# A change to a kernel

A Trainium2 kernel in raw Bass. Each change is traced through the code before it is run; then its result is given, and at the end why.

## The inputs

From the reference program:

~~~python
D_MODEL = 1024
BATCH = 1
SEQ = 512
DEPTH = 1
CHUNK = 64
QBLK = 128
ATT_HEADS = 16
ATT_HEAD_DIM = 64
ATT_WIDTH = ATT_HEADS * ATT_HEAD_DIM
POOL_WINDOWS = (2, 4, 8, 16)
POOL_GROUPS = len(POOL_WINDOWS)
POOL_WIDTH = D_MODEL
POOL_GROUP_DIM = POOL_WIDTH // POOL_GROUPS
SSM_EXPAND = 2
SSM_INNER = SSM_EXPAND * D_MODEL
SSM_HEAD_DIM = 64
SSM_HEADS = SSM_INNER // SSM_HEAD_DIM
SSM_GROUPS = 4
SSM_HEADS_PER_GROUP = SSM_HEADS // SSM_GROUPS
SSM_STATE = 128
SSM_CONV = 4
SSM_CONV_DIM = SSM_INNER + 2 * SSM_GROUPS * SSM_STATE
N_BRANCHES = 3
N_EXPERTS = 16
N_EXPERT_GROUPS = 4
EXPERTS_PER_GROUP = N_EXPERTS // N_EXPERT_GROUPS
TOP_K = 2
EXPERT_DFF = 512
MOE_BLOCK = 256
DEEPNORM_ALPHA = (2 * DEPTH) ** 0.25
DEEPNORM_BETA = (8 * DEPTH) ** -0.25
LN_EPS = 1e-5
RMS_EPS = 1e-6
IN_SPLITS = (ATT_WIDTH, ATT_WIDTH, ATT_WIDTH, ATT_HEADS, POOL_WIDTH,
             SSM_INNER, SSM_CONV_DIM, SSM_HEADS, N_BRANCHES * D_MODEL)
IN_WIDTH = sum(IN_SPLITS)
DEPTH_2 = 2
def setup_inputs(seed=0):
    out = dict(first_inputs(seed))
    for name, value in second_inputs(seed + 1).items():
        if name != "x":
            out[name + "_2"] = value
    return out
def setup_inputs(seed=0):
    import zlib
    import numpy as np
    out = dict(_drawn_inputs(seed))
    spreads = {}
    factors = {'b_forget': 44.68,
     'pool_scale': 3.384,
     'conv_b': 8.0,
     'd_skip': 6.687,
     'ssm_norm_w': 3.836,
     'b_ada': 2.943,
     'ln_ffn_b': 2.697,
     'mla_q_norm_2': 8.0,
     'mla_kv_norm_2': 8.0,
     'ssm_log_dt_2': 61.976,
     'ssm_a_re_2': 64.0,
     'ssm_a_im_2': 55.736,
     'ssm_b_re_2': 64.0,
     'ssm_b_im_2': 64.0,
     'ssm_c_re_2': 64.0,
     'ssm_c_im_2': 64.0,
     'ssm_b_glu_2': 64.0,
     'mlp_b1_2': 8.0,
     'mlp_b2_2': 6.092,
     'mod_mix_b_2': 8.0,
     'mod_ffn_b_2': 5.072,
     'ln_mix_b_2': 3.735,
     'ln_ffn_b_2': 3.889}
    for name, (base, spread) in spreads.items():
        noise = np.random.default_rng([zlib.crc32(name.encode()), seed]).standard_normal(out[name].shape)
        drawn = base * np.exp(spread * noise) if base else spread * noise
        out[name] = __import__('jax').numpy.asarray(drawn.astype(out[name].dtype))
    for name, factor in factors.items():
        out[name] = (out[name] * factor).astype(out[name].dtype)
    return out
~~~

## The kernel

This version passes the check below. Parts that the changes do not touch are left out, as marked.

~~~python
from contextlib import ExitStack, contextmanager
import math
import concourse.bass as bass
from concourse import mybir
F32 = mybir.dt.float32
I32 = mybir.dt.int32
F32R = mybir.dt.float32r
ALU = mybir.AluOpType
ACT = mybir.ActivationFunctionType
AX = mybir.AxisListType
P = 128
D = 1024
KD = D // P
T = 512
TB = T // P
STRIP = 512
FT = STRIP // P
HALF = STRIP // 2
HT = HALF // P
HEADS, HD = 16, 64
# ... lines 21 to 38 left out
NE, EG, DFF = 16, 4, 512
KE = DFF // P
# ... lines 41 to 45 left out
MLA_HEADS, NOPE, ROPE, VD = 8, 128, 64, 128
QL, KVL = 256, 128
GC, STATE = 16, 64
# ... lines 49 to 72 left out
    at, places = 0, {}
    for name, rows in VECTORS:
# ... lines 75 to 92 left out
class Kernel:
    def __init__(self, nc, stack, ins):
        self.nc, self.stack, self.ins = nc, stack, ins
# ... lines 96 to 104 left out
        self.ps = stack.enter_context(nc.psum_tensor("banks", [P, 8, 512], F32))
    def sb(self, name, shape, dt=F32, stack=None):
        row = 4 * math.prod(shape[1:])
        return (stack or self.stack).enter_context(self.nc.sbuf_tensor(name, shape, dt, align_bytes=ALIGN if row >= ALIGN else 32))
# ... lines 109 to 116 left out
    def clear(self, sp):
        for x in self.finished:
            sp.sem_clear(x)
        for x, n in self.primed:
            sp.sem_inc(x, n)
def constant_tiles(k):
    places, groups = vector_places()
    k.places = places
    k.ident = k.sb("ident", [P, P])
    k.ones = k.sb("ones", [P, P])
    k.future_mask = k.sb("future_mask", [P, P])
# ... lines 128 to 131 left out
    k.silu_c = k.sb("silu_c", [P, 2, KD])
    k.mod = k.sb("mod", [P, 48 + 4 * 24])
    k.x = k.sb("x", [P, KD, T])
# ... lines 135 to 141 stand in the diff
    ps, places, w_in, w_ada = k.ps, k.places, k.ins["w_in"][0], k.ins["w_ada"][0]
    groups = vector_places()[1]
    rows_of = {"conv_w": "k (j p) -> (k j) p", "ssm_a_re_2": "(two j) s -> j two s", "ssm_a_im_2": "(two j) s -> j two s"}
    HK = KD // 2
    STRIPS, WHOLE = 4, 2
    ADDED = tuple(st for st in range(STRIPS) if st != WHOLE)
    QK, QS = 2, 4
    with k.stage("opening", "rows_zeroed", "first_rows", "rows_loaded", *(f"x_loaded{b}" for b in range(TB)), "pool_step", "consts_ready",
                 "first_turned", "params_turned", "params_copied", "block_turned", "x_copied", "summed", "mean_ready", "squared", "log_done",
                 "root_done", "scaled", "n_turned", "n_copied", "exp_done", "silu_step", "silu_done", *(f"strip{n}" for n in range(2 * STRIPS)),
                 "vec_step", "acc_done", "whole_done", "cols_summed", "mod_step", "forget_loaded", "w_high", "w_low", "h_act", "h_dve",
                 "h_high", "h_low", "products_done") as (block, s, sb):
        rows = sb("rows", [P, groups, P])
# ... lines 155 to 159 left out
        f_raw, f_parts = sb("f_raw", [P, KD, P]), sb("f_parts", [P, 2, KD, P], F32R)
# ... lines 161 to 168 left out
        def load_rows(eng, names, sem):
            for name in names:
# ... lines 171 to 176 left out
                dst = rows[at % P:at % P + n, at // P, :]
                if name in ("ssm_a_re_2", "ssm_a_im_2"):
                    dst = dst.rearrange("j (two s) -> j two s", two=2)
# ... lines 180 to 182 left out
        def _(sp):
# ... lines 184 to 188 left out
            for n in range(2 * STRIPS):
                src = columns(w_ada[n % 2 * HK * P:(n % 2 + 1) * HK * P, :], n // 2 * STRIP)
# ... lines 191 to 322 left out
        def _(dve):
# ... lines 324 to 331 left out
            def matvec(n):
                st = ADDED[n]
# ... lines 334 to 345 left out
            def modulation():
                b, first, then = places["b_ada"][0], FT * WHOLE, FT * (WHOLE + 1)
                mod, bias = k.mod[:, 0:2 * KD], k.cols[:, b:b + 2 * KD]
# ... lines 349 to 355 left out
            def low(n):
                dve.wait_ge(s["w_high"], n + 1)
                raw, w = (f_raw[:], f_parts) if n == 0 else (k.qkv_raw[:, 0, n - 1], qkv[:, n - 1])
                dve.tensor_tensor(w[:, 1], raw, w[:, 0].bitcast(F32), ALU.subtract).then_inc(s["w_low"], 1)
# ... lines 360 to 394 left out
def strip(k, slot, kt=KD):
# ... lines 396 to 405 left out
        rows = lambda w, first: [columns(w[first:first + D, :], n * HALF, HALF) for n in range(o)]
# ... lines 407 to 427 left out
    def low(self, dve, n):
        dve.wait_ge(self.high_done, n + 1)
        dve.tensor_tensor(self.parts[:, n % 2, 1], raw_half(self.k, n), self.parts[:, n % 2, 0].bitcast(F32), ALU.subtract).then_inc(self.low_done, 1)
# ... lines 431 to 453 left out
    def __init__(self, k, s, sb, parts=None):
# ... lines 455 to 459 left out
    def load(self, sp, n, src, base=0):
# ... lines 461 to 473 left out
    def low(self, dve, n, base=0):
        s = self.s
        dve.wait_ge(s["high_done"], base + n + 1)
        dve.tensor_tensor(self.parts[:, n % 2, 1], self.raw(n), self.parts[:, n % 2, 0].bitcast(F32),
                          ALU.subtract).then_inc(s["low_done"], 1)
# ... lines 479 to 491 left out
    def __init__(self, k, block, s, sb, w, x=None, then=None, x_parts=None, ahead=None, parts=None):
# ... lines 493 to 536 left out
def scan_softmax(k, s, units, scores, p_tiles, pt_tiles, values, nmax, rsum, rinv):
    ps, n_units = k.ps, len(units)
# ... lines 539 to 579 left out
            dve.tensor_reduce(nmax[:, n:n + 1], ps[:, n % 3, 0:(b + 1) * P], AX.X, ALU.max, negate=True).then_inc(s["max_done"], 1)
# ... lines 581 to 585 left out
            dve.tensor_scalar(row, row, rinv[:, n:n + 1], None, ALU.mult).then_inc(s["probs_done"], 1)
# ... lines 587 to 592 left out
    def scalar(act, i):
        base = n_units * i
        def exponent(n):
            b = units[n][1]
            act.wait_ge(s["max_done"], base + n + 1)
            if n >= 3:
                act.wait_ge(s["turned"], base + n - 2)
            act.activation(p_tiles[:, n % 3, 0:(b + 1) * P], ps[:, n % 3, 0:(b + 1) * P], ACT.Exp, bias=nmax[:, n:n + 1],
                           accum_out=rsum[:, n:n + 1]).then_inc(s["exp_done"], 1)
        def copy_turned(n):
            b = units[n][1]
            act.wait_ge(s["turned"], base + n + 1)
            if n >= 2:
                act.wait_ge(s["weighed"], 1 + base + n - 1)
            act.activation(pt_tiles[:, n % 2, 0:(b + 1) * P], ps[:, 3 + n % 2, 0:(b + 1) * P], ACT.Copy).then_inc(s["turned_copied"], 1)
# ... lines 608 to 613 left out
SOFTMAX = ("scores_done", "exp_done", "probs_done", "turned", "turned_copied", "weighed", "max_done", "soft_step", "o_copied")
def attention_stage(k, o, scratch, parts, halves):
    ps, w_in = k.ps, k.ins["w_in"][0]
    pairs, duals = HEADS // 2, TB
    UNITS = 2 * duals
# ... lines 619 to 639 stand in the diff
            def load_mod(m):
                i, j = m // MOD_HALVES, m % MOD_HALVES
                layer, strip_no = i // (pairs // 2), i % (pairs // 2) * MOD_STRIPS + j // 2
                rows = slice(j % 2 * MOD_KD * P, (j % 2 + 1) * MOD_KD * P)
                w = mod_matrices[strip_no // (3 * D // STRIP)][layer][rows, :]
# ... lines 645 to 666 stand in the diff
                    if i == pairs - 1 and j == 0:
# ... lines 668 to 675 stand in the diff
        def _(pe):
            def project(i, j, first, last):
                bank = (4, 5, 7)[j] if i == 0 else 7
                if first == 0:
                    pe.wait_ge(s["w_low"], 3 * i + j + 1)
                    if i > 0 and j == 0:
                        pe.wait_ge(s["v_copied"], i)
                    elif i > 0:
                        pe.wait_ge(s["proj_copied"], 3 * i + j)
# ... lines 685 to 688 left out
                if last == KD:
                    mm.then_inc(s["proj_done"], 1)
            def turn_values(i):
                pe.wait_ge(s["proj_copied"], 3 * i + 3)
                for b in range(TB):
                    mm = pe.transpose(ps[:, 7, b * P:(b + 1) * P], vt[:, b * P:(b + 1) * P], k.ident[:])
# ... lines 695 to 718 stand in the diff
            def weigh(i, b):
                if b == 0:
                    pe.wait_ge(s["v_copied"], i + 1)
                    if i > 0:
                        pe.wait_ge(s["o_copied"], i)
                pe.wait_ge(s["turned_copied"], UNITS * i + 2 * b + 2)
                for kb in range(b + 1):
                    for hh in range(2):
                        rows = slice(hh * HD, (hh + 1) * HD)
                        mm = pe.matmul(ps[rows, 6, b * P:(b + 1) * P], v[:, i % 2, kb, rows], pt_tiles[:, hh, kb * P:(kb + 1) * P],
                                       start=(kb == 0), stop=(kb == b))
# ... lines 730 to 743 stand in the diff
                    if b + 1 < duals:
                        scores(i, b + 1)
                    elif i + 1 < pairs:
                        scores(i + 1, 0)
                    if i + 1 < pairs:
                        if b < 3:
                            project(i + 1, b, 0, KD // 2)
                        else:
                            turn_values(i + 1)
                    if i > 0 and b == 1:
                        pe.wait_ge(s["mod_copied"], i)
                    turn(i, b)
# ... lines 756 to 763 stand in the diff
                act.wait_ge(k.qkv_loaded[i % 2], 48 * (i // 2 + 1))
                if i > 0:
                    act.wait_ge(s["proj_done"], 3 * (i - 1) + j + 1)
                act.activation(parts[:, j, 0], raw[:, i % 2, j], ACT.Copy).then_inc(s["w_high"], 1)
            def evict(i, j):
                act.wait_ge(s["proj_done"], 3 * i + j + 1)
                dst = (qt[:, i % 2, :], kt[:, i % 2, :], vt)[j]
                src = ps[:, (4, 5, 7)[j] if i == 0 else 7, :]
                act.activation(dst, src, ACT.Copy, scale=-HD ** -0.5 if j == 0 else 1.0).then_inc(s["proj_copied"], 1)
# ... lines 773 to 775 left out
            def exponent(i, b):
                for hh in range(2):
                    unit, n = UNITS * i + 2 * b + hh, (b + 1) * P
                    act.wait_ge(s["max_done"], unit + 1)
                    if unit >= 4:
                        act.wait_ge(s["turned"], unit - 3)
                    at = unit % UNITS
                    act.activation(p_tiles[:, unit % 4, 0:n], ps[:, unit % 4, 0:n], ACT.Exp, bias=nmax[:, at:at + 1], scale=-1.0,
                                   accum_out=rsum[:, at:at + 1]).then_inc(s["exp_done"], 1)
            def copy_turned(i, b):
                for hh in range(2):
                    unit, n = UNITS * i + 2 * b + hh, (b + 1) * P
                    act.wait_ge(s["turned"], unit + 1)
# ... lines 789 to 808 stand in the diff
            copy_values(0)
            exponent(0, 0)
            for i in range(pairs):
                for b in range(duals):
                    if b + 1 < duals:
                        exponent(i, b + 1)
# ... lines 815 to 827 stand in the diff
            def low(i, j):
                dve.wait_ge(s["w_high"], 3 * i + j + 1)
                dve.tensor_tensor(parts[:, j, 1], raw[:, i % 2, j], parts[:, j, 0].bitcast(F32), ALU.subtract).then_inc(s["w_low"], 1)
            def row_max(i, b):
                n = (b + 1) * P
# ... lines 833 to 842 stand in the diff
                for hh in range(2):
                    unit = UNITS * i + 2 * b + hh
                    at = unit % UNITS
                    dve.wait_ge(s["exp_done"], unit + 1)
                    dve.reciprocal(rinv[:, at:at + 1], rsum[:, at:at + 1]).then_inc(s["inv_done"], 1)
                for hh in range(2):
                    unit = UNITS * i + 2 * b + hh
                    at = unit % UNITS
                    dve.wait_ge(s["inv_done"], unit + 1)
                    row = p_tiles[:, unit % 4, 0:n]
                    dve.tensor_scalar(row, row, rinv[:, at:at + 1], None, ALU.mult).then_inc(s["probs_done"], 1)
# ... lines 854 to 857 left out
            def matvec(i, first, last):
                for n in range(first, last):
                    j, kk = n // MOD_KD, n % KD
                    m = MOD_HALVES * i + j
                    acc, w, by = mod_sum[:, i % 2, j // 2], mod_w[m % MOD_SLOTS][:, kk % MOD_KD, :], k.silu_c[:, 1, kk:kk + 1]
                    if kk % MOD_KD == 0:
                        dve.wait_ge(s[f"mod_loaded{m % MOD_SLOTS}"], 16 * (m // MOD_SLOTS + 1))
                    if kk == 0:
                        if i >= 2:
                            dve.wait_ge(s["mod_summed"], i - 1)
                        ins = dve.tensor_scalar(acc, w, by, None, ALU.mult)
                    else:
                        ins = dve.scalar_tensor_tensor(out=acc, in0=w, scalar=by, in1=acc, op0=ALU.mult, op1=ALU.add)
                    if kk % MOD_KD < MOD_KD - 1:
                        mod_step(ins)
# ... lines 873 to 878 stand in the diff
            forget(dve.tensor_scalar(f_v, ps[0:HEADS, 0, :], bias[:], None, ALU.add))
# ... lines 880 to 889 stand in the diff
                for b in range(duals):
                    if b + 1 < duals:
                        row_max(i, b + 1)
                    elif i + 1 < pairs:
# ... lines 894 to 897 left out
                    if i + 2 < pairs and b >= 1:
                        low(i + 2, b - 1)
                    matvec(i, per * b, per * (b + 1))
            copy_out(pairs - 1)
        @block.gpsimd
        def _(pool):
            pool.wait_ge(s["mod_copied"], pairs)
            for j, bias in enumerate(("mod_mix_b_2", "mod_ffn_b_2")):
                at, b = 48 + 48 * j, k.places[bias][0]
                pool.tensor_tensor(k.mod[:, at:at + 48], k.mod[:, at:at + 48], k.cols[:, b:b + 48], ALU.add).then_inc(s["mod_out"], 1)
            pool.wait_ge(s["mod_out"], 2)
            for first in range(48 + KD, 48 + 96, 3 * KD):
                pool.tensor_scalar(k.mod[:, first:first + 2 * KD], k.mod[:, first:first + 2 * KD], 1.0, None, ALU.add).then_inc(s["mod_out"], 1)
# ... lines 911 to 918 left out
def ssm_column(t):
    kind, i, c = ssm_tiles()[t]
# ... lines 921 to 927 left out
        self.at = 0
# ... lines 929 to 934 left out
def ssm_stage(k, ys, halves, plain):
    ps = k.ps
    H, NH = R_SSM, G_SSM * R_SSM
    NC = NC_SSM
# ... lines 939 to 951 left out
    with k.stage("ssm", "w_high", "w_low", "tile_done", "u_copied", "conv_step", "conv_done",
# ... lines 953 to 959 left out
        at = (RAWS + 2) * KD * P
# ... lines 961 to 976 left out
        dt, acs, e, t1, t2, ones = (xbc[1][0:NH, n, :] for n in range(NC))
        acs_parts = sb("acs_parts", [NH, 2, T], F32R)
        pick = sb("pick", [NH, NH], F32R)
        dt_bias, a_log, d_col = k.dt_bias, k.a_log, k.d_col
        at = NC * T + T + CONV
# ... lines 982 to 1168 left out
        def _(act):
# ... lines 1170 to 1249 left out
            for i in range(G_SSM):
# ... lines 1251 to 1256 left out
                if i == 0:
# ... lines 1258 to 1262 left out
                    turned = ps[:, 5, 0:2 * TB * NH].rearrange("p (j c h) -> p j c h", j=2, c=TB)
# ... lines 1264 to 1299 left out
            def low(t):
                if t < TILES:
                    dve.wait_ge(s["w_high"], t + 1)
                    dve.tensor_tensor(parts[:, t % SPLITS, 1], raw[:, t % RAWS], parts[:, t % SPLITS, 0].bitcast(F32),
                                      ALU.subtract).then_inc(s["w_low"], 1)
# ... lines 1305 to 1487 left out
ADA_FIRST, ADA_STRIPS = 4, 8
class LaterStrips:
# ... lines 1490 to 1494 left out
    def load(self, sp, n):
# ... lines 1496 to 1498 left out
        src = columns(self.w[n % 2 * HK * P:(n % 2 + 1) * HK * P, :], (ADA_FIRST + n // 2) * STRIP)
# ... lines 1500 to 1522 left out
        bank = (KD - 1, 0)[half]
        for st in range(n):
# ... lines 1525 to 1531 left out
        at = ADA_FIRST * FT + n * half
# ... lines 1533 to 1535 left out
        at, n = ADA_FIRST * FT, ADA_STRIPS * FT
# ... lines 1537 to 1542 left out
    ps = k.ps
# ... lines 1544 to 1620 left out
            def low(phase):
                for kk in range(KD):
                    dve.wait_ge(s["x_high"], KD * (phase - 1) + kk + 1)
                    dve.tensor_tensor(parts[:, 1, kk], x[:, (phase - 1) * KD + kk, :], parts[:, 0, kk].bitcast(F32),
                                      ALU.subtract).then_inc(s["x_low"], 1)
# ... lines 1626 to 1648 left out
def pool_stage(k, halves, pooled, merged):
    ps = k.ps
# ... lines 1651 to 1654 left out
    with k.stage("pool", "zeroed", "zeros_ready", "counted", "copied", "vec_step", "windowed", "w_loaded", "gate_ready", "tile_done",
# ... lines 1656 to 1732 left out
        def _(dve):
            step = Steps(dve, s["vec_step"])
            def window_means(n):
                for c in tiles(n):
                    g = c // gk
                    dve.wait_ge(s["copied"], c + 1)
                    src, bufs = u[:, c, :], (a, b)
                    for j in range(g + 1):
                        dst = bufs[j % 2]
                        step(dve.tensor_tensor(dst[:, PAD:], src[:, PAD:], src[:, PAD - 2 ** j:PAD + T - 2 ** j], ALU.add))
                        src = dst[:, :]
# ... lines 1744 to 1768 left out
    ps = k.ps
# ... lines 1770 to 1857 left out
ONE, SHIFT, BIAS, WIDE = NE, NE + 1, 2 * NE + 1, 2 * NE + 2
# ... lines 1859 to 1862 left out
        at = (k.nc.sbuf_top - self.ROOM) // ALIGN * ALIGN
        self.wide = k.nc.alloc_sbuf_tensor_at("router_wide", [P, KD, WIDE], F32, offset=at)
# ... lines 1865 to 1869 left out
        k, at = self.k, self.k.places["ln_mix_b"][0]
# ... lines 1871 to 1878 left out
class Experts:
# ... lines 1880 to 1887 left out
        self.rows = k.rows.rearrange("(p n) d -> p n d", p=P)
# ... lines 1889 to 1905 left out
    def load(self, sp, n, h, e=None):
# ... lines 1907 to 1910 left out
        if h < 4:
            src = w.rearrange("e (p k) n -> p (e k) n", p=P)[:, h % 2 * KE:(h % 2 + 1) * KE, :]
        else:
            src = w.rearrange("e (k p) n -> p (e k) n", p=P)[:, :, h % 2 * STRIP:(h % 2 + 1) * STRIP]
# ... lines 1915 to 1924 left out
    def low(self, dve, n, h):
        dve.wait_ge(self.high_done, self.done[n, h])
        dve.tensor_tensor(self.low_part(h), self.raw(h), self.high_part(h).bitcast(F32), ALU.subtract).then_inc(self.low_done, 1)
# ... lines 1928 to 1934 left out
def routing_stage(k, m, mod_rows, router):
    ps = k.ps
# ... lines 1937 to 1940 left out
    with k.stage("routing", "consts_ready", "centred", "x_copied", "x_kept", "n_ready", "rows_ready", "rows_loaded", "wide_loaded", "scaled", "x_ready", "y_turned",
# ... lines 1942 to 1945 left out
        wide, const = router.wide, sb("const", [P, WIDE])
# ... lines 1947 to 1960 left out
        earlier, later = sb("earlier", [P, P]), sb("later", [P, EG, EG])
        number, back = sb("number", [P, NE]), sb("back", [P, NE])
        spill_no = sb("spill_no", [1, SPILL])
        ones = sb("one_each", [P, NE])
        cnt, over, end, late = (sb(n, [P, NE]) for n in ("cnt", "over", "end", "late"))
        passed_by, pos, q, slot, low, cmp = (sb(n, [P, TB, NE]) for n in ("passed_by", "pos", "q", "slot", "low", "cmp"))
# ... lines 1967 to 2224 left out
def experts_stage(k, m):
    ps = k.ps
    w1, w3, w2 = k.ins["w_exp_gate"][0], k.ins["w_exp_up"][0], k.ins["w_exp_down"][0]
    with ExitStack() as tiles, k.stage("experts", "x_turned", "x_high", "x_low", "sig_done", "gated", "hidden_done", "hidden_turned", "hidden_high", "hidden_low",
# ... lines 2229 to 2231 left out
                 primed=("gate_done", "up_done", "down_done", "spill_x_turned", "spill_x_copied", "spill_turned", "y_copied0", "y_copied1",
# ... lines 2233 to 2328 left out
        def _(act):
            wide = ps[:, 0:2, :].rearrange("p b n -> p (b n)")
# ... lines 2331 to 2369 left out
            def copy_rows(n):
                act.wait_ge(s["spill_x_turned"], 1 + n + 1)
                act.wait_ge(s["up_done"], 1 + n)
                act.activation(xt_plain[:, 0, 0:4, :], ps[:, 0, :].rearrange("p (c n) -> p c n", c=4), ACT.Copy).then_inc(s["spill_x_copied"], 1)
# ... lines 2374 to 2422 left out
            def copy_rows(n):
                dve.wait_ge(s["spill_x_turned"], 1 + n + 1)
                dve.wait_ge(s["up_done"], 1 + n)
                dve.tensor_copy(xt_plain[:, 0, 4:8, :], ps[:, 1, :].rearrange("p (c n) -> p c n", c=4)).then_inc(s["spill_x_copied"], 1)
# ... lines 2427 to 2441 left out
    ps = k.ps
    with k.stage("combine", "gate_loaded", "x_loaded", "first_scaled", "added", "vec_step", "mean_ready", "squared", "log_done", "root_done", "normed", "turned",
                 "x_ready") as (block, s, sb):
        rows = [m.plain[:, 2 * j:2 * j + 2].rearrange("p h n -> p (h n)").rearrange("p (b d) -> p b d", b=TB) for j in range(2)]
# ... lines 2446 to 2531 left out
    ps = k.ps
    half = ROPE // 2
# ... lines 2534 to 2618 left out
def rotate(step, dve, out, src, raw, swapped, cos, sin, scale, last=None):
    half = ROPE // 2
# ... lines 2621 to 2624 left out
    ins = dve.tensor_tensor(out[:], raw[:], swapped[:], ALU.add)
# ... lines 2626 to 2633 left out
        self.k, self.s, self.ps = k, s, k.ps
# ... lines 2635 to 2644 left out
    ps = k.ps
    scale = 1.0 / math.sqrt(NOPE + ROPE)
# ... lines 2647 to 2796 left out
                dve.tensor_reduce(u.nmax[:, g:g + 1], ps[:, g % 3, 0:n], AX.X, ALU.max, negate=True).then_inc(s["max_done"], 1)
# ... lines 2798 to 2802 left out
                dve.tensor_scalar(row, row, u.rinv[:, g:g + 1], None, ALU.mult).then_inc(s["probs_done"], 1)
# ... lines 2804 to 2844 left out
        s, ones = self.s, self.k.ones[:]
        pe.wait_ge(s["d_added"], KD - 3)
        pe.matmul(self.mean, ones, self.d_sum, start=True, stop=False)
        pe.wait_ge(s["q_added"], KD - 3)
        pe.matmul(self.var, ones, self.q_sum, start=True, stop=False)
# ... lines 2850 to 2866 left out
        act.activation(self.q_sum, self.mean, ACT.Square, scale=1.0 / D).then_inc(s["spread"], 1)
# ... lines 2868 to 2872 left out
        act.activation(self.rstd, self.rstd, ACT.Exp, scale=-0.5).then_inc(s["root_done"], 1)
# ... lines 2874 to 2885 left out
        before = self.x[:, 0, :] if c == 1 else self.d_sum
# ... lines 2887 to 2892 left out
        before = self.sq[:, 0, :] if c == 1 else self.q_sum
# ... lines 2894 to 2923 left out
def tail_stage(k, layer, w_mix, x_parts, big, divided, out=None, ahead=None, beside=None):
    ps, w1, w2 = k.ps, k.ins["mlp_w1_2"][layer], k.ins["mlp_w2_2"][layer]
    mix, ffn, last = 48 + 24 * layer, 96 + 24 * layer, out is not None
    STEPS, RES = 2, KD // HT
    HK = K2 // STEPS
# ... lines 2929 to 3181 left out
            def low(n):
                dve.wait_ge(s["high_done"], n + 1)
                dve.tensor_tensor(w_part(n, 1), raw_half(k, n), w_part(n, 0).bitcast(F32), ALU.subtract).then_inc(s["low_done"], 1)
# ... lines 3185 to 3270 left out
class S5Tables:
    def __init__(self, k, decay):
# ... lines 3273 to 3279 left out
        self.responses = k.nc.dram_tensor("s5_kernels", (P, 2 * S5_TILES * GC), F32, kind="Internal").ap()
S5_PART = 8
class S5Parameters:
    SEMS = ("dt_loaded", "b_loaded", "exp_done", "vec_step", "part_ready", "part_stored")
    TURNS = S5_TILES // S5_PART
    V_TILES = 4
    VS = S5_TILES // V_TILES
    PARTS = VS + TURNS
    def __init__(self, k, sb):
        J, C = S5_TILES, S5_CHUNK
        self.k = k
        at = 2 * (C + 1) * J
# ... lines 3292 to 3303 left out
        self.turns_out = k.nc.dram_tensor("s5_rotations", (P, 2 * J * S5_CHUNKS), F32, kind="Internal").ap()
        self.v_out = k.nc.dram_tensor("s5_inputs", (P, 2 * J * C * GC), F32, kind="Internal").ap()
# ... lines 3306 to 3437 left out
class S5Responses:
    SEMS = ("c_loaded", "d_loaded", "zeroed", "vec_step", "c_turned", "c_copied", "x_out", "v_loaded")
    PART = S5_PART
    def __init__(self, k, par, room, sb):
        J = S5_TILES
# ... lines 3443 to 3450 left out
        at = [(q % 2 * 2 + r) * n for r in range(2)]
# ... lines 3452 to 3465 left out
        dst = (self.k.x[:], self.k.h)[half].rearrange("p k t -> p (k t)")
# ... lines 3467 to 3491 left out
        eye = k.ident[S5_LAST, P - GC:P].rearrange("p (g j c) -> p g j c", g=1, j=1).to_broadcast([P - 96, 2, J, GC])
# ... lines 3493 to 3517 left out
def s5_stage(k, tab, par, resp, u, g, g_parts, parts, raw):
    ps = k.ps
    J, C, JQ = S5_TILES, S5_CHUNK, S5_PART
# ... lines 3521 to 3526 left out
    with k.stage("s5", "v_loaded", "turn_loaded", "zeroed", "k_done", "k_copied", "k_final", "k_stored", "k_loaded", "b_turned", "b_copied",
# ... lines 3528 to 3735 left out
        def _(dve):
            step = Steps(dve, s["vec_step"])
            def scan(b):
# ... lines 3739 to 3751 left out
                two = step.start(dve.tensor_tensor(w[:, 1], w[:, 1], m[:, 1], ALU.subtract))
# ... lines 3753 to 3790 left out
            def low(b):
                for i, c in enumerate(of(b)):
                    dve.wait_ge(s["g_high"], 2 * b + i + 1)
                    dve.tensor_tensor(g_parts[:, 1, c], g[:, c, :], g_parts[:, 0, c].bitcast(F32), ALU.subtract).then_inc(s["g_low"], 1)
# ... lines 3795 to 3812 left out
    ps, w = k.ps, k.ins["ssm_w_glu_2"][0]
# ... lines 3814 to 3898 left out
        rows, cols = slice(n % 2 * self.HK * P, (n % 2 + 1) * self.HK * P), slice(n // 2 * STRIP, (n // 2 + 1) * STRIP)
# ... lines 3900 to 3903 left out
    def low(self, dve, n, done):
        dve.tensor_tensor(self.half_of(n, 1), self.raw(n), self.half_of(n, 0).bitcast(F32), ALU.subtract).then_inc(done, 1)
def s5_in_stage(k, u, source, tab, resp):
    ps = k.ps
# ... lines 3908 to 3953 left out
    at = -(-k.nc.sbuf_base // ALIGN) * ALIGN
# ... lines 3955 to 3963 left out
        sb = lambda n, shape: k.sb(n, shape, stack=branch)
# ... lines 3965 to 3976 left out
        both = 2 * S5_TILES * 2 * GC
# ... lines 3978 to 3988 left out
        at = -(-nc.sbuf_base // ALIGN) * ALIGN
# ... lines 3990 to 3999 left out
            mod_rows = nc.dram_tensor("mod_rows", (3, D), F32, kind="Internal").ap()
# ... lines 4001 to 4043 left out
    arrays, ins = {}, {}
# ... lines 4045 to 4047 left out
        ins[name] = nc.dram_tensor(f"in_{name}_dram", a.shape, _mybir.dt.from_np(a.dtype), kind="ExternalInput").ap()
# ... lines 4049 to 4052 left out
~~~

## The check

Each version is built for the chip and then run in the instruction-level simulator with its race detector on. The run must end, and the outputs must be finite and agree with the reference within bounds. A version can fail by a data race, a semaphore race, a deadlock, NaN or inf, wrong values, a read of memory that it has not written, or a refusal by the build. The simulator fills memory that was never written with NaN and refuses most reads of bytes that still belong to an earlier tile. The race detector takes semaphore waits and drains, with what follows from them, as order. Queue order serves between TensorE's matmuls and transposes, except in the row-tile case below; on another engine it does not order a compute instruction's write after an earlier compute instruction's read, whatever the distance. It also counts as data races, when nothing orders them, two engines on one PSUM bank and 32-partition quadrant, reads included; two matmuls from different row tiles of one tiling mode into one bank and quadrant; and two Pool instructions in which different Q7 cores both read or both write the same 16 partitions, the cores being counted from each operand's start partition. A wait on an engine's compute instruction covers its earlier compute instructions. Most reads of SBUF or PSUM bytes last written under another tensor's name are refused, padding included.

## Change 1, to the kernel above

~~~diff
--- before.py
+++ after.py
@@ -135,7 +135,6 @@
     k.rows = k.nc.dram_tensor("expert_rows", (NBLK * P, D), F32, kind="Internal").ap()
     k.token_x = k.nc.dram_tensor("token_x", (P, TB * D), F32, kind="Internal").ap()
     k.x_store = k.nc.dram_tensor("x_store", (P, KD * T), F32, kind="Internal").ap()
-    k.forget_store = k.nc.dram_tensor("forget_store", (HEADS, T), F32, kind="Internal").ap()
     k.col = lambda name, j=0: k.cols[:, places[name][0] + j:places[name][0] + j + 1]
 FIRST_ROWS = ("c", "b_ada", "pool_scale", "conv_b", "ssm_norm_w", "ln_mix_g", "ln_mix_b")
 def opening_stage(k, plain, xt, xn, qkv):
@@ -619,21 +618,24 @@
     MOD_SLOTS, MOD_HALVES = 3, 6
     MOD_STRIPS, MOD_KD = MOD_HALVES // 2, KD // 2
     MOD_TILES = MOD_STRIPS * FT
+    GROUP = 32
     mod_matrices = (k.ins["mod_mix_w_2"], k.ins["mod_ffn_w_2"])
     with k.stage("attention", "bias_loaded", "forget_step", "forget_act", "w_high", "w_low", "proj_done", "proj_copied", "v_turned", "v_copied",
-                 "f_summed", "f_stored", "f_loaded0", "f_loaded1", "mask_ready", "scores_done", "max_done", "exp_done", "inv_done", "probs_done", "turned", "turned_copied",
+                 "f_high", "f_ready", "scores_done", "max_done", "exp_done", "inv_done", "probs_done", "turned", "turned_copied",
                  "weighed", "o_copied", "mod_loaded0", "mod_loaded1", "mod_loaded2", "mod_step", "mod_used", "mod_summed",
-                 "mod_copied", "mod_out", primed=("w_high", "w_low") * 3 + ("proj_done",)) as (block, s, sb):
+                 "mod_rows_copied", "mod_turned", "mod_copied", "mod_out", primed=("w_high", "w_low") * 3 + ("proj_done",)) as (block, s, sb):
         raw, mod_w = k.qkv_raw, k.mod_w
         bias = sb("bias", [HEADS, 1])
-        f_v, f_e, f_ln, ones, f_sum = (scratch[0:HEADS, j, :] for j in (0, 1, 2, 3, 7))
+        f_v, f_e, f_ln, ones, neg_f = (scratch[0:HEADS, j, :] for j in (0, 1, 2, 3, 7))
         qt, kt = sb("qt", [P, 2, T]), sb("kt", [P, 2, T])
         v = sb("v", [P, 2, TB, P])
         p_tiles, pt_tiles, vt = scratch[:, 0:4, :], scratch[:, 4:6, :], scratch[:, 6, :]
-        f_rows = sb("f_rows", [P, 2, 2, T])
-        eye, mask = sb("eye", [P, P], F32R), sb("mask", [P, P], F32R)
+        wide_mask = sb("wide_mask", [P, T])
+        f_parts = sb("f_parts", [HEADS, 2, T], F32R)
+        pick = sb("pick", [HEADS, HEADS], F32R)
         nmax, rsum, rinv = sb("nmax", [P, UNITS]), sb("rsum", [P, UNITS]), sb("rinv", [P, UNITS])
         mod_sum = sb("mod_sum", [P, 2, MOD_STRIPS, STRIP])
+        mod_rows = sb("mod_rows", [MOD_STRIPS * GROUP, 2, HALF])
         @block.sync
         def _(sp):
             k.clear(sp)
@@ -645,22 +647,9 @@
                 if m >= MOD_SLOTS:
                     sp.wait_ge(s["mod_used"], m - MOD_SLOTS + 1)
                 sp.dma_start(mod_w[m % MOD_SLOTS], columns(w, strip_no % (3 * D // STRIP) * STRIP)).then_inc(s[f"mod_loaded{m % MOD_SLOTS}"], 16)
-            def load_forget(i):
-                src = k.forget_store[2 * i:2 * i + 2, :].rearrange("(o h) t -> o h t", o=1).to_broadcast([P, 2, T])
-                sp.dma_start(f_rows[:, i % 2], src).then_inc(s[f"f_loaded{i % 2}"], 16)
             sp.dma_start(bias[:], k.ins["b_forget"].rearrange("l h -> h l")).then_inc(s["bias_loaded"], 16)
-            for j in range(MOD_SLOTS):
-                load_mod(j)
-            sp.wait_ge(s["f_summed"], 1)
-            sp.dma_start(k.forget_store, f_sum).then_inc(s["f_stored"], 16)
-            sp.wait_ge(s["f_stored"], 16)
-            load_forget(0)
-            load_forget(1)
             for i in range(pairs):
                 for j in range(MOD_HALVES):
-                    if i >= 1 and i + 1 < pairs and j == MOD_SLOTS:
-                        sp.wait_ge(s["max_done"], UNITS * i)
-                        load_forget(i + 1)
                     if j == (MOD_SLOTS if i == 0 else 0) and i + 2 < pairs:
                         sp.wait_ge(s["w_low"], 3 * (i + 1))
                         load_qkv(k, sp, i + 2)
@@ -668,8 +657,7 @@
                         sp.wait_ge(s["w_low"], 3 * pairs)
                         for n in range(3):
                             halves.load(sp, n)
-                    if MOD_HALVES * i + j >= MOD_SLOTS:
-                        load_mod(MOD_HALVES * i + j)
+                    load_mod(MOD_HALVES * i + j)
             sp.wait_ge(s["mod_used"], MOD_HALVES * pairs - 2)
             halves.load(sp, 3)
         @block.tensor
@@ -695,24 +683,29 @@
                 mm.then_inc(s["v_turned"], 1)
             def scores(i, b):
                 n = (b + 1) * P
-                if b == 0:
-                    pe.wait_ge(s["proj_copied"], 3 * i + 2)
+                wide = max(n, HALF)
+                for hh in range(2):
+                    unit = UNITS * i + 2 * b + hh
+                    if unit >= 4:
+                        pe.wait_ge(s["exp_done"], unit - 3)
+                    if b == 0:
+                        pe.wait_ge(s["proj_copied"], 3 * i + 2)
+                    for x in range(2):
+                        pe.matmul(ps[:, unit % 4, 0:wide], pick[:, 2 * i + hh:2 * i + hh + 1].to_broadcast([HEADS, P]),
+                                  f_parts[:, x, 0:wide], start=(x == 0), stop=False)
                 for hh in range(2):
                     unit, rows = UNITS * i + 2 * b + hh, slice(hh * HD, (hh + 1) * HD)
-                    if unit >= 4:
-                        pe.wait_ge(s["exp_done"], unit - 3)
-                    pe.matmul(ps[:, unit % 4, 0:n], qt[rows, i % 2, b * P:n], kt[rows, i % 2, 0:n], start=True, stop=False)
-                for hh in range(2):
-                    unit = UNITS * i + 2 * b + hh
-                    pe.matmul(ps[:, unit % 4, b * P:n], eye[:], mask[:], start=False, stop=True).then_inc(s["scores_done"], 1)
+                    pe.matmul(ps[:, unit % 4, 0:n], qt[rows, i % 2, b * P:n], kt[rows, i % 2, 0:n], start=False,
+                              stop=True).then_inc(s["scores_done"], 1)
             def turn(i, b):
+                if b == 0 and i > 0:
+                    pe.wait_ge(s["turned_copied"], UNITS * i)
+                    sum_mod(i - 1)
                 for hh in range(2):
                     unit = UNITS * i + 2 * b + hh
                     pe.wait_ge(s["probs_done"], unit + 1)
                     if unit >= 2:
                         pe.wait_ge(s["turned_copied"], unit - 1)
-                    if hh == 0 and b == 0 and i > 0:
-                        sum_mod(i - 1)
                     for kb in range(b + 1):
                         mm = pe.transpose(ps[:, 4 + hh, kb * P:(kb + 1) * P], p_tiles[:, unit % 4, kb * P:(kb + 1) * P], k.ident[:])
                     mm.then_inc(s["turned"], 1)
@@ -730,14 +723,22 @@
                 mm.then_inc(s["weighed"], 1)
             def sum_mod(i):
                 pe.wait_ge(s["mod_used"], MOD_HALVES * (i + 1))
-                for c in range(MOD_TILES):
-                    mm = pe.matmul(ps[:, 4, HALF + c:HALF + c + 1], mod_sum[:, i % 2, c // FT, c % FT * P:(c % FT + 1) * P],
-                                   k.ones[:, 0:1], start=True, stop=True)
+                for half in range(2):
+                    for st in range(MOD_STRIPS):
+                        mm = pe.matmul(ps[st * GROUP:(st + 1) * GROUP, 4 + half, HALF:], k.ones[:, 0:GROUP],
+                                       mod_sum[:, i % 2, st, half * HALF:(half + 1) * HALF], start=True, stop=True)
                 mm.then_inc(s["mod_summed"], 1)
+            def turn_mod(i):
+                pe.wait_ge(s["mod_rows_copied"], i + 1)
+                n = MOD_STRIPS * GROUP
+                for half in range(2):
+                    for f in range(HT):
+                        mm = pe.transpose(ps[:, 4 + half, HALF + f * P:HALF + f * P + n], mod_rows[:, half, f * P:(f + 1) * P], k.ident[0:n, 0:n])
+                mm.then_inc(s["mod_turned"], 1)
             project(0, 1, 0, KD)
             project(0, 2, 0, KD)
             turn_values(0)
-            pe.wait_ge(s["mask_ready"], 2)
+            pe.wait_ge(s["f_ready"], 4)
             scores(0, 0)
             for i in range(pairs):
                 for b in range(duals):
@@ -756,8 +757,11 @@
                     if i + 1 < pairs and b < 3:
                         project(i + 1, b, KD // 2, KD)
                     weigh(i, b)
+                    if i > 0 and b == 0:
+                        turn_mod(i - 1)
             pe.wait_ge(s["turned_copied"], UNITS * pairs)
             sum_mod(pairs - 1)
+            turn_mod(pairs - 1)
         @block.scalar
         def _(act):
             def high(i, j):
@@ -789,20 +793,28 @@
                     if unit >= 2:
                         act.wait_ge(s["weighed"], (unit - 2) // 2 + 1)
                     act.activation(pt_tiles[:, hh, 0:n], ps[:, 4 + hh, 0:n], ACT.Copy).then_inc(s["turned_copied"], 1)
+            def copy_rows(i):
+                act.wait_ge(s["mod_summed"], i + 1)
+                act.activation(mod_rows[:], ps[0:MOD_STRIPS * GROUP, 4:6, HALF:], ACT.Copy).then_inc(s["mod_rows_copied"], 1)
             def copy_mod(i):
-                act.wait_ge(s["mod_summed"], i + 1)
+                act.wait_ge(s["mod_turned"], i + 1)
                 layer, first = i // (pairs // 2), i % (pairs // 2) * MOD_TILES
                 at = 48 + 48 * (first // (3 * KD)) + 3 * KD * layer + first % (3 * KD)
-                act.activation(k.mod[:, at:at + MOD_TILES], ps[:, 4, HALF:HALF + MOD_TILES], ACT.Copy).then_inc(s["mod_copied"], 1)
+                dst = k.mod[:, at:at + MOD_TILES].rearrange("p (st e f) -> p st e f", st=MOD_STRIPS, e=2)
+                src = ps[:, 4:6, HALF:].rearrange("p e (f n) -> p e f n", f=HT)[:, :, :, 0:MOD_STRIPS * GROUP:GROUP]
+                for e in range(2):
+                    ins = act.activation(dst[:, :, e, :], src[:, e].rearrange("p f n -> p n f"), ACT.Copy)
+                ins.then_inc(s["mod_copied"], 1)
             act.preload_act_table_set("natural_log_exp_and_others")
-            act.activation(eye[:], k.ident[:], ACT.Copy).then_inc(s["mask_ready"], 1)
-            act.activation(mask[:], k.future_mask[:], ACT.Copy, scale=-1.0).then_inc(s["mask_ready"], 1)
+            act.activation(pick[:], k.ident[0:HEADS, 0:HEADS], ACT.Copy, scale=-1.0).then_inc(s["f_ready"], 1)
             act.wait_ge(s["forget_step"], 3)
             act.activation(f_e, f_e, ACT.Exp).then_inc(s["forget_act"], 1)
             act.wait_ge(s["forget_act"], 1)
             act.activation(f_ln, f_e, ACT.Ln, bias=1.0).then_inc(s["forget_act"], 1)
             evict(0, 0)
             high(1, 0)
+            act.wait_ge(s["forget_step"], 6)
+            act.activation(f_parts[:, 0], neg_f, ACT.Copy).then_inc(s["f_high"], 1)
             for j in range(1, 3):
                 evict(0, j)
                 high(1, j)
@@ -815,13 +827,16 @@
                     elif i + 1 < pairs:
                         exponent(i + 1, 0)
                         copy_values(i + 1)
+                    if i > 0 and b == 1:
+                        copy_mod(i - 1)
                     copy_turned(i, b)
                     if i > 0 and b == 0:
-                        copy_mod(i - 1)
+                        copy_rows(i - 1)
                     if i + 1 < pairs and b < 3:
                         evict(i + 1, b)
                         if i + 2 < pairs:
                             high(i + 2, b)
+            copy_rows(pairs - 1)
             copy_mod(pairs - 1)
         @block.vector
         def _(dve):
@@ -833,10 +848,8 @@
                 for hh in range(2):
                     unit = UNITS * i + 2 * b + hh
                     at = unit % UNITS
-                    if b == 0 and hh == 0:
-                        dve.wait_ge(s[f"f_loaded{i % 2}"], 16 * (i // 2 + 1))
                     dve.wait_ge(s["scores_done"], unit + 1)
-                    dve.tensor_tensor_reduce(out=ps[:, unit % 4, 0:n], in0=ps[:, unit % 4, 0:n], in1=f_rows[:, i % 2, hh, 0:n], scale=1.0,
+                    dve.tensor_tensor_reduce(out=ps[:, unit % 4, 0:n], in0=ps[:, unit % 4, 0:n], in1=wide_mask[:, T - n:T], scale=1.0,
                                              scalar=3e38, op0=ALU.add, op1=ALU.min, accum_out=nmax[:, at:at + 1]).then_inc(s["max_done"], 1)
             def normalise(i, b):
                 n = (b + 1) * P
@@ -873,6 +886,8 @@
                     else:
                         ins.then_inc(s["mod_used"], 1)
                         dve.wait_ge(s["mod_used"], m + 1)
+            dve.memset(wide_mask[:, 0:T - P], 0.0).then_inc(s["f_ready"], 1)
+            dve.tensor_scalar(wide_mask[:, T - P:], k.future_mask[:], -1.0, None, ALU.mult).then_inc(s["f_ready"], 1)
             forget = Steps(dve, s["forget_step"])
             forget(dve.memset(ones, 1.0))
             dve.wait_ge(s["bias_loaded"], 16)
@@ -880,10 +895,14 @@
             forget(dve.scalar_tensor_tensor(out=f_e, in0=f_v, scalar=-1.0, in1=f_v, op0=ALU.mult, op1=ALU.min))
             dve.wait_ge(s["forget_act"], 2)
             forget(dve.tensor_scalar(f_v, f_v, 0.0, None, ALU.min))
-            forget(dve.tensor_tensor(f_ln, f_v, f_ln, ALU.subtract))
-            dve.tensor_tensor_scan(f_sum, ones, f_ln, 0.0, ALU.mult, ALU.add).then_inc(s["f_summed"], 1)
-            for j in range(3):
-                low(1, j)
+            forget(dve.tensor_tensor(f_ln, f_ln, f_v, ALU.subtract))
+            forget(dve.tensor_tensor_scan(neg_f, ones, f_ln, 0.0, ALU.mult, ALU.add))
+            low(1, 0)
+            dve.wait_ge(s["f_high"], 1)
+            dve.tensor_tensor(f_parts[:, 1], neg_f, f_parts[:, 0].bitcast(F32), ALU.subtract).then_inc(s["f_ready"], 1)
+            low(1, 1)
+            low(1, 2)
+            dve.wait_ge(s["f_ready"], 4)
             row_max(0, 0)
             per = MOD_HALVES * MOD_KD // duals
             for i in range(pairs):
~~~

### Trace

1. Hunks in order.
- `forget_store` in DRAM goes.
- Names: `GROUP = 32`; semaphores `f_high`, `f_ready`, `mod_rows_copied`, `mod_turned` come; `f_summed`, `f_stored`, `f_loaded0/1`, `mask_ready` go. `f_sum` becomes `neg_f` (scratch 7). `f_rows`, `eye`, `mask` go; `wide_mask`, `f_parts`, `pick`, `mod_rows` come.
- SP: the forget round trip goes; `load_mod` runs for every m in the loop.
- PE: `scores` adds the forget term by two F32R matmuls, banks 0-3, then q·k; `sum_mod` moves to rows in banks 4 and 5, upper half; `turn_mod` is new; the start wait becomes `f_ready` 4.
- ACT: `pick`, the high part of `neg_f`, `copy_rows`, and `copy_mod` moved to b == 1.
- DVE: `row_max` reads `wide_mask`; mask setup, sign flip, low part.

2. Space. Removed per partition: 8192 + 512 + 512 = 9216 bytes. Added: 2048 + 4096 + 64 + 2048 = 8256. The stage shrinks.

3. Sign. The old scan summed min(v,0) - ln(1+e), giving F. The new subtraction is reversed, so `neg_f` = -F, and `pick` is -1 times the identity. Column 2i+hh, broadcast to 128 columns over 16 rows, gives (-1)(-F) = F in every output row. Scores carry -q·k/8 through `scale=-HD ** -0.5`, so PSUM holds F - s, as the old add produced. High plus low parts restore the fp32 value closely. Values agree.

4. Mask. `wide_mask[:, T - n:T]` at b = 0 is columns 384:512, the negated future mask; at b = 3 it is 384 zeros and then the mask. The diagonal block is at b*128, so it lands right. Writers are the memset (0:384) and `tensor_scalar` (384:512), each with an `f_ready` increment, and the reader waits for `f_ready` 4 on DVE. Its orientation is that of eye.T @ mask. The DVE operation still has a single PSUM input.

5. Does `f_ready` reach exactly 4, and from ordered instructions? ACT `pick` 1, the two mask writes 2, the low part 1: total 4. Only the value 4 is waited on, so it requires all of them. The low part reads `neg_f` after `f_high` 1, which ACT raises after `forget_step` 6. The steps are memset, bias add, stt, min, subtract and scan: six. The scan is therefore complete when the low part reads it.

6. Start-up deadlock? ACT: exp at step 3, Ln, `evict(0, 0)`, `high(1, 0)`, then step 6. DVE reaches 6 once `forget_act` is 2, issued earlier by ACT. DVE `low(1, 0)` needs only `high(1, 0)`, ahead of ACT's wait. Then `f_high`, then `low(1, 1)` follows `evict(0, 1)` and `high(1, 1)`. PE's `turn_values(0)` needs three evictions, and then `f_ready`. No cycle. Bank 0 is read by DVE for the bias add, and PE's first write there follows `f_ready` 4, whose DVE increment is later than that read.

7. SP without the preloads. m = 0, 1, 2 load unguarded, m = 3 waits `mod_used` 1, a middle m = 20 waits 18, the last m = 47 waits 45. At i = 0, j = 3 `w_low` 3 is met by the primed value. The waits removed guarded only `f_rows` and its DRAM copy, which no printed line uses any more.

8. `scores`, units 0, 1: no `exp_done` wait; f matmuls write 0:256 of banks 0 and 1 with `start` only on x = 0, then q·k adds on 0:128. Bits set by the f matmuls make q·k accumulate. Unit 4 (b = 2) waits `exp_done` 1, which covers unit 0's ACT read, itself behind DVE's `max_done`. For i+1, b = 0 the first unit 8i+8 waits `exp_done` 8i+5, from `exponent(i, 2)`, which ACT reaches without needing `scores(i+1, 0)`. At b = 0 columns 128:256 hold only the F term and nobody reads them.

9. Is there a row-tile conflict? The f matmul has K = 16 at partition 0; q·k has K = 64 at partition 0 or 64. For hh = 1 these are disjoint rows in one bank. The check counts different row tiles of one tiling mode; a 16-row operand sits in a 32-row strip and q·k in 64 rows, which are different modes. Two q·k matmuls of one bank have the same hh, because unit % 4 keeps parity. The Trainium skill does not say how a mode change is ordered, so some risk stays.

10. `sum_mod(i-1)` in `turn(i, 0)`: `turned_copied` 8i shows ACT finished reading banks 4, 5 through unit 8i-1. Output [32, 256] at partitions 0, 32, 64, columns 256:512; operands are [128, 32] and [128, 256]. Each `start` clears only bits, and the transposes of `turn(i, 0)` use columns 0:128 and overwrite. `mod_used` 6i comes from DVE's matvec of (i-1, 3), issued before `normalise(i, 0)`. No cycle.

11. `copy_rows(i-1)` follows `copy_turned(i, 0)` on ACT, so `turned` 8i+2 has passed and PE has ended its writes to banks 4 and 5. PE next writes them in `turn_mod(i-1)`, after `mod_rows_copied` i. Between the two lie project (bank 7) and weigh (bank 6). The 96x2x256 source is wholly written by the six matmuls.

12. `turn_mod`: in [96, 128], identity [96, 96], out [128, 96] at 256 or 384. `copy_mod` takes columns 0, 32, 64 of each 128. Destination (st, e, f) index is 4st + 2e + f, which equals the old c = st*4 + block with block = 2*half + f. Shapes are [P, 3, 2] on both sides. The increment on the second activation covers the first.

13. Could `turn(i, 1)` collide with `copy_mod`'s read? The retained `pe.wait_ge(s["mod_copied"], i)` at b == 1 precedes it. Liveness: ACT runs `exponent(i, 2)` before `copy_mod`, needing `scores(i, 2)`, which PE issues before that wait; `scores(i, 2)` in turn follows `turn_mod(i-1)`, which needs only the earlier `copy_rows`. It closes.

14. Reuse of `mod_rows`: `copy_rows(i)` comes after `copy_mod(i-1)`, which waited `mod_turned` i. Reuse of `mod_sum`: the matvec of i waits `mod_summed` i-1, from `sum_mod(i-2)`, still the last reader. Tail: `sum_mod(7)`, `copy_rows(7)`, `turn_mod(7)`, `copy_mod(7)` chain on counts of 8; Pool waits `mod_copied` 8, one per pair.

15. Scratch reuse: `exponent(0, 0)` overwrites `f_v` and `f_e` after `max_done`, later on DVE than the forget steps. `neg_f` in scratch 7 is not part of the p, pt or vt slices.

16. No fault found. The riskiest new accesses are the upper halves of banks 4 and 5, shared by sums, transposes and two ACT copies; the `mod_copied` wait before `turn(i, 1)` and `mod_rows_copied` before `turn_mod` order PE's next writes there after those two copies. The remaining doubt is the 16-row F matmul mixed with 64-row tiles in one bank. The forecast is a pass.

Verdict before the run: it passes the check (chance of passing: 77 in 100).

### Result

The version passed the check. It also gave the right result on a Trainium2 chip.

## Why change 1 passed

A near version failed with a data race:

~~~text
PsumBankConflict: PSUM bank conflict (core 0): Activation READ(banks) and the earlier PE WRITE(banks) both use PSUM bank 4, partitions 0-31, and nothing orders them: the earlier instruction is PE instruction #367 and engine Activation is only synchronized with PE instructions through #366.
Prior Instruction I-1025 :  PE Matmult wait:S[attention_mod_used]>=6 out=[dt.float32@banks_set+2304:[[4096, 32], [1, 256]]] in=[dt.float32@attention_mod_sum_set:[[3072, 128], [1, 256]], dt.float32@ones_set:[[128, 128], [1, 32]]] start_tensor_calc=True stop_tensor_calc=True tile_size=(128, 32) tile_position=(0, 0) 
[cut]
~~~

From that version to this one (the hunks that bear on the fault; 12 others are left out):

~~~diff
--- before.py
+++ after.py
@@ -698,15 +684,22 @@
             def scores(i, b):
                 n = (b + 1) * P
-                if b == 0:
-                    pe.wait_ge(s["proj_copied"], 3 * i + 2)
+                wide = max(n, HALF)
+                for hh in range(2):
+                    unit = UNITS * i + 2 * b + hh
+                    if unit >= 4:
+                        pe.wait_ge(s["exp_done"], unit - 3)
+                    if b == 0:
+                        pe.wait_ge(s["proj_copied"], 3 * i + 2)
+                    for x in range(2):
+                        pe.matmul(ps[:, unit % 4, 0:wide], pick[:, 2 * i + hh:2 * i + hh + 1].to_broadcast([HEADS, P]),
+                                  f_parts[:, x, 0:wide], start=(x == 0), stop=False)
                 for hh in range(2):
                     unit, rows = UNITS * i + 2 * b + hh, slice(hh * HD, (hh + 1) * HD)
-                    if unit >= 4:
-                        pe.wait_ge(s["exp_done"], unit - 3)
-                    pe.matmul(ps[:, unit % 4, 0:n], qt[rows, i % 2, b * P:n], kt[rows, i % 2, 0:n], start=True, stop=False)
-                for hh in range(2):
-                    unit = UNITS * i + 2 * b + hh
-                    pe.matmul(ps[:, unit % 4, b * P:n], eye[:], mask[:], start=False, stop=True).then_inc(s["scores_done"], 1)
+                    pe.matmul(ps[:, unit % 4, 0:n], qt[rows, i % 2, b * P:n], kt[rows, i % 2, 0:n], start=False,
+                              stop=True).then_inc(s["scores_done"], 1)
             def turn(i, b):
+                if b == 0 and i > 0:
+                    pe.wait_ge(s["turned_copied"], UNITS * i)
+                    sum_mod(i - 1)
                 for hh in range(2):
                     unit = UNITS * i + 2 * b + hh
@@ -714,6 +707,4 @@
                     if unit >= 2:
                         pe.wait_ge(s["turned_copied"], unit - 1)
-                    if hh == 1 and b == 0 and i > 0:
-                        sum_mod(i - 1)
                     for kb in range(b + 1):
                         mm = pe.transpose(ps[:, 4 + hh, kb * P:(kb + 1) * P], p_tiles[:, unit % 4, kb * P:(kb + 1) * P], k.ident[:])
~~~

The riskiest place is `sum_mod`, which now writes the upper halves of both banks 4 and 5, the banks from which Activation also copies turned probabilities. This version calls it ahead of the `for hh in range(2):` loop of `turn(i, 0)`, after `pe.wait_ge(s["turned_copied"], UNITS * i)`. That wait ends all copies through unit 8i-1. The copy of unit 8i waits for `turned` 8i+1, raised by a transpose issued after the sums. A wait on an engine's compute instruction covers its earlier compute instructions, so this copy is ordered behind the sums.

The near version called it at `hh == 1 and b == 0`, after unit 8's transpose had already raised `turned` to 9 (i = 1). Activation could then read bank 4 while PE wrote it. The message fits: PE #367 waits `attention_mod_used` >= 6, that is `sum_mod(0)`, writes offset 2304 = 4*512 + 256, and Activation was synchronized only through #366. The reader is likely `copy_turned` of unit 8.

The deciding rule is in the stated check and in the Trainium skill's PSUM page: two engines on one bank and quadrant conflict, even at different columns. The kernel before the change wrote bank 4 alone at hh 0, before that transpose, with `turned_copied` at 8i-1 covering its last reader.

The trace in hindsight. Step 10 decided it, with step 11. Step 10 cites `turned_copied` 8i, which closes the earlier readers; it does not say why the copy of unit 8i, the near version's likely reader, cannot overlap the sums. That is the call's place ahead of the transposes. Step 10's claim that the matvec of (i-1, 3) comes before `normalise(i, 0)` rests on a left-out call, and step 5's count of six on the left-out `Steps` class. Step 9's doubt, 16-row and 64-row matmuls in one bank, is settled for this kernel by the checker's pass and the right chip result.

To carry over. When PE gains a write to a PSUM bank that another engine also reads, check both the copies that must have ended before it and whether the next copy's wait is raised by a PE instruction after that write, even where the columns differ.
